# A change to a kernel

A Trainium2 kernel in raw Bass. Each change is traced through the code before it is run; then its result is given, and at the end why.

## The inputs

From the reference program:

~~~python
D_MODEL = 1024
BATCH = 1
SEQ = 256
DEPTH = 2
HEAD_DIM = 64
N_SB = 6
N_DSA = 6
N_IDX = 8
IDX_DIM = 64
TOPK_MAX = 256
N_HG = 4
HG_DK = 128
HG_DV = 64
D_FF = 4 * D_MODEL
ROPE_THETA = 500000.0
ROT_DIM = HEAD_DIM // 4
Q_BLOCK = 128
HG_CHUNK = 64
EPS = 1e-6
F_MIN = 1e-12
NEG = -1e30
W_SB = N_SB * HEAD_DIM
W_DSA = N_DSA * HEAD_DIM
W_HF = N_HG * HG_DK
W_HV = N_HG * HG_DV
IDX_SCALE = (IDX_DIM * N_IDX) ** -0.5
SPLITS = (W_SB, W_SB, W_SB,
          W_DSA, HEAD_DIM, HEAD_DIM,
          N_IDX * IDX_DIM, IDX_DIM, N_IDX,
          W_HF, W_HF, W_HV, W_HV,
          D_MODEL, D_MODEL, D_MODEL)
D_IN = sum(SPLITS)
DEPTH_2 = 1
MEM_LEN = 256
GRID_W = 64
NA_HEADS = D_MODEL // (2 * HEAD_DIM)
NA_WIN_ROWS = 8
NA_WIN_COLS = 16
DIL_PAIRS = ((128, 1), (512, 4), (2048, 16))
DIL_GROUPS = len(DIL_PAIRS)
DIL_HEADS_PER_GROUP = D_MODEL // (4 * HEAD_DIM)
DIL_HEADS = DIL_GROUPS * DIL_HEADS_PER_GROUP
DIL_BLOCK = 128
MEM_HEADS = 4
T5_BUCKETS = 32
T5_MAX_DIST = 1024
def setup_inputs(seed=0):
    out = dict(first_inputs(seed))
    for name, value in second_inputs(seed + 1).items():
        if name != "x":
            out[name + "_2"] = value
    return out
def setup_inputs(seed=0):
    import zlib
    import numpy as np
    out = dict(_drawn_inputs(seed))
    spreads = {}
    factors = {'norm_mix': 3.234,
     'qn_dsa': 5.829,
     'kn_dsa': 6.961,
     'hgrn_lb': 3.562,
     'hgrn_onorm': 4.469,
     'g_mix_2': 8.0,
     'qk_gain_2': 4.251,
     't5_table_2': 4.041,
     'g_mem_2': 8.0,
     'b_r1_2': 64.0,
     'b_r2_2': 34.768,
     'na_rpb_2': 4.558,
     'g_ffn_2': 8.0}
    for name, (base, spread) in spreads.items():
        noise = np.random.default_rng([zlib.crc32(name.encode()), seed]).standard_normal(out[name].shape)
        drawn = base * np.exp(spread * noise) if base else spread * noise
        out[name] = jnp.asarray(drawn.astype(out[name].dtype))
    for name, factor in factors.items():
        out[name] = (out[name] * factor).astype(out[name].dtype)
    return out
~~~

## The kernel

This version passes the check below. Parts that the changes do not touch are left out, as marked.

~~~python
import math
from contextlib import ExitStack
import numpy as np
import concourse.bass as bass
from concourse import mybir
F32 = mybir.dt.float32
U32 = mybir.dt.uint32
ALU = mybir.AluOpType
ACT = mybir.ActivationFunctionType
AX = mybir.AxisListType
P = 128
T = 256
NT = T // P
D = 1024
KD = D // P
DEPTH = 2
HD = 64
EPS = 1e-6
F_MIN = 1e-12
NEG = -1e30
N_SB, N_DSA, N_IDX, N_HG, HG_DV, HG_CHUNK = 6, 6, 8, 4, 64, 64
SPLITS = [("sq", 384), ("sk", 384), ("sv", 384), ("dq", 384), ("dk", 64), ("dv", 64), ("iq", 512),
          ("ik", 64), ("iw", 8), ("hq", 512), ("hf", 512), ("hi", 256), ("hg", 256),
          ("gsb", 1024), ("gdsa", 1024), ("ghg", 1024)]
COL = {}
# ... lines 26 to 29 left out
D_IN = _at
IDX_SCALE = float((64 * N_IDX) ** -0.5)
TOPK = 64
RH = 18
D_FF = 4 * D
NF = D_FF // P
NA_HEADS, DIL_HPG, DIL_G, MEM_HEADS = 8, 4, 3, 4
IN2 = 4096
GRID = 64
N_EXP, N_GRP, EPG = 32, 4, 8
D_EXP = 512
DIL = ((128, 1), (512, 4), (2048, 16))
SLOTS = 4
CAP = 32
QUADS = N_EXP // 4
QCH = 12
MSLOTS = 12
EXP_SLOT = (8, 9, 11, 3, 0, 6, 7, 4, 5, 1, 10, 2)
HALVES = 10
OWN = 11
DMA_SCRATCH = 2048
RING = 6
PAIR_ORDER = (4, 5, 0, 1, 2, 3, 6, 7)
P_ORDER = (3, 4, 5, 7, 6, 0, 1, 2)
PT_NEEDS = (5, 5, 6, 6, 2, 2, 2, 3, 3, 3, 4, 1)
DIL_UNITS, NA_UNITS = 4, 12
PT_GAIN = (0, 0, 1, 1, 2, 2, 2, 3, 3, 3, 4, 5)
PROJ = (("d", 512, 2), ("iq", 512, 2), ("ik", 72, 2), ("kv", 512, 2), ("hi", 256, 2), ("hg", 256, 2), ("sv", 384, 2),
        ("hf", 512, 4), ("hq", 512, 4), ("sk", 384, 3), ("sq", 384, 3))
FM = {n: (n, w - 1) for n, _, w in PROJ[-4:]}
def projections(l):
    return [p for p in PROJ if l == 0 or p[0] != "kv"]
def chunks_of_layer(l):
    c = [(n, "w_mem_kv_2", 0, 0, w) if n == "kv" else (n, "w_in", 0, COL["dq" if n == "d" else n], w)
         for n, w, _ in projections(l)]
    c += [(("g", j), "w_in", 0, COL["gsb"] + 512 * j, 512) for j in range(6)]
    c += [(("br", j), "w_br", 0, 512 * j, 512) for j in range(2)]
    c += [(("wo", j), "w_out", 0, 512 * j, 512) for j in range(2)]
    c += [(("up", j), "w_up", 0, 512 * j, 512) for j in range(8)]
    c += [(("down", c4), "w_down", 256 * c4, 0, 1024) for c4 in range(8)]
    return [((l, key), 0 if key == "kv" else l, name, r0, 8, c0, w) for key, name, r0, c0, w in c]
def chunks_of_block2():
    c = [(("p", j), "w_in_2", 0, 512 * j, 512) for j in P_ORDER]
    c += [(("wo", j), "w_out_2", 0, 512 * j, 512) for j in range(2)]
    return [((2, key), 0, name, r0, 8, c0, w) for key, name, r0, c0, w in c]
def attn_steps(n):
    s = []
    for u in range(n + 3):
        for kind, v in (("dl", u), ("dn", u - 1), ("dt", u - 2), ("dp", u - 3)):
            if 0 <= v < n:
                s.append((kind, v))
    return s
def block2_steps():
    def p(c, i):
        return [("p", c, i, half) for half in range(2)]
    def turns(*pairs):
        return [("pt", c2) for c2 in pairs]
    def unit(u):
        return [st for st in (("dl", u), ("dn", u - 1), ("dt", u - 2), ("dp", u - 3))
                if (st[1] >= NA_UNITS - 8) and st[1] < 16]
    def w(n, i, *ks):
        return [("w", n, i, k) for k in ks]
    s = p(4, 0) + p(4, 1) + [("sg", 1)] + p(5, 0) + p(5, 1) + [("sg", 2)] + turns(4, 5, 6)
    s += p(7, 0) + p(7, 1) + [("sg", 3)] + turns(7, 8, 9) + [("nb",), ("tb",)]
    p6, p0, p1, p2 = [p(c, 0) + p(c, 1) for c in (6, 0, 1, 2)]
    s += [p6[0], ("dl", 0), p6[1], ("dl", 1), ("dn", 0), p6[2], ("dl", 2), ("dn", 1)]
    s += [p6[3], ("dt", 0), p0[0], ("dl", 3), ("dn", 2), p0[1], ("dt", 1), p0[2], ("dp", 0), ("dn", 3), ("dt", 2)]
    s += [p0[3], ("dp", 1), ("dt", 3), ("sg", 4), p1[0], ("dp", 2), p1[1], ("dp", 3)]
    s += [p1[2]] + turns(0, 1) + [p1[3], ("sg", 5)] + p2[:2] + turns(2, 3) + p2[2:] + [("tb",)]
    s += unit(4) + unit(5) + turns(10, 11)
    fill = {6: w(0, 0, 4), 7: w(0, 1, 4), 8: w(0, 0, 5), 9: w(0, 1, 5)}
    for k in range(4):
        fill[10 + 2 * k], fill[11 + 2 * k] = w(0, 0, k), w(0, 1, k)
    for u in range(6, 19):
        four = unit(u)
        s += four[:1] + fill.get(u, []) + four[1:]
    s += w(0, 0, 6) + w(0, 1, 6) + w(1, 0, 4, 5, 0, 1) + w(0, 0, 7) + w(0, 1, 7) + w(1, 0, 2, 3, 6, 7)
    return s + [("th",)] + w(1, 1, 4, 5, 0, 1, 2, 3, 6, 7)
B2 = block2_steps()
WO_FIRST, WO_LAST = 4, 7
PRODUCTS = ("m1", "m4", "m5", "m2", "m7", "m3", "m6")
ADDS = {"m1": ((0, 0, 1), (1, 1, 1)), "m4": ((0, 0, 1), (1, 0, 1)), "m5": ((0, 0, -1), (0, 1, 1)),
        "m2": ((1, 0, 1), (1, 1, -1)), "m7": ((0, 0, 1),), "m3": ((0, 1, 1), (1, 1, 1)), "m6": ((1, 1, 1),)}
DOWN_THERE = (("m7", "m2"), ("m3", "m6"))
UP_ORDER = ("m1", "m5", "m4", "m2", "m6", "m3", "m7")
UP_PLACE = {"m2": ("ux", 0), "m6": ("ux", 1), "m3": ("ux", 2), "m7": ("ux", 3),
            "m1": ("uy", 0), "m5": ("uy", 1), "m4": ("uy", 2)}
UP_ENDS = {"m7": "ux", "m4": "uy"}
LATE_GATES = 4
def mixer_steps():
    gates = iter([("g", m) for m in range(24)])
    def g(n=1):
        return [next(gates) for _ in range(n)]
    s = [("hf", m) for m in range(4)] + [("rt", c) for c in range(9)] + [("hq", m) for m in range(4)]
    s.append(("hp",))
    half = N_IDX // 2
    s += [("ix", 0, j) for j in range(half)] + [("sk", 0)] + [("ix", 0, j) for j in range(half, N_IDX)] + [("tk", 0)]
    s += [("sk", m) for m in (1, 2)] + [("sq", m) for m in range(3)] + [("t5",)]
    s += [("ix", 1, j) for j in range(N_IDX)] + [("tk", 1)]
    s += [("z", c) for c in range(3)] + g(2) + [("ln",)] + g(2)
# ... lines 130 to 144 left out
MIX = mixer_steps()
BESIDE_HEADS = [s[1] for s in MIX[MIX.index(("z", 0)):MIX.index(("u", 2))] if s[0] == "g"]
class Banks:
    def __init__(self, full, free):
        self.full_sem, self.free_sem = full, free
        self.uses, self.fulls = [0] * 8, [0] * 8
        self.turn, self.long_turn, self.ring = 0, 0, RING
        self.at = {}
    def give(self, key, long=False, told=True):
        if long:
            b = RING + self.long_turn % 2
            self.long_turn += 1
        else:
            b = self.turn % self.ring
            self.turn += 1
        self.give_at(key, b, told)
    def give_at(self, key, b, told=True):
        assert key not in self.at, key
        self.at[key] = (b, self.uses[b], self.fulls[b] if told else None)
        self.uses[b] += 1
        self.fulls[b] += told
    def bank(self, key):
        return self.at[key][0]
    def full(self, key):
        b, _, f = self.at[key]
        return self.full_sem[b], f + 1
    def freed(self, key):
        b, u, _ = self.at[key]
        return self.free_sem[b], u + 1
    def before(self, key):
        b, u, _ = self.at[key]
        return self.free_sem[b], u
def build(nc, a, out):
    ctx = ExitStack()
    with ctx:
        ctx.enter_context(nc.allow_non_contiguous_dma(reason="parameter columns of a few KiB"))
        def sb(name, shape, dt=F32):
            return ctx.enter_context(nc.sbuf_tensor(name, shape, dt))
        def sem(name):
            return ctx.enter_context(nc.semaphore(name))
        CW = a["c_main"].shape[1]
        FIRST = P + DEPTH * KD
# ... lines 187 to 191 left out
        REGION = 27584
        region = sb("region", [P, REGION + CW])
        cst = region[:, REGION:REGION + CW]
        class Cutter:
            def __init__(self, tile, end, at=0):
                self.tile, self.end, self.at = tile, end, at
            def cut(self, *dims):
                n = math.prod(dims)
                v = self.tile[:, self.at:self.at + n]
                self.at += n
                assert self.at <= self.end, self.at
                if len(dims) == 2:
                    v = v.rearrange("p (a b) -> p a b", a=dims[0])
                elif len(dims) == 3:
                    v = v.rearrange("p (a b c) -> p a b c", a=dims[0], b=dims[1])
                return v
        CST = Cutter(region, REGION + CW, REGION)
# ... lines 209 to 246 left out
        A = Cutter(region, REGION)
# ... lines 248 to 250 left out
        RT = A.cut(9, T)
        ymul = [Cutter(region, REGION, at_RT + 768 * j).cut(768) for j in range(2)]
        at_R = A.at
        R = A.cut(NT, RH, HD)
        mixT = Cutter(region, REGION, at_R).cut(KD, T)
        E = [Cutter(region, REGION, at_R + 1024 * j).cut(N_HG, T) for j in range(2)]
# ... lines 257 to 284 left out
        M = Cutter(region, REGION)
# ... lines 286 to 295 left out
        C = Cutter(region, REGION)
# ... lines 297 to 299 left out
        def slot_at(j):
            return at_live - 4096 * (HALVES - j)
        assert C.at <= slot_at(6)
        C6, C7 = Cutter(region, slot_at(7), slot_at(6)), Cutter(region, slot_at(8), slot_at(7))
        PT = {c2: C6.cut(2, T) for c2 in (4, 5, 6, 7, 8, 9, 2, 3)}
# ... lines 305 to 308 left out
        def PTt(c):
            return PT[c // 2][:, c % 2, :]
# ... lines 311 to 317 left out
        def prb2(u):
            if u % 3 == 0:
                return (own_flat if u < DIL_UNITS else hT_flat)[:, 0:1536]
            return xn2_flat[:, 0:1536] if u % 3 == 1 else PP[:, 0, 1536:3072]
# ... lines 322 to 324 left out
        def oT2(c):
            if c < 4:
                return PP[:, 0, T * c:T * c + T]
            if c < 6:
                return dil_out[:, T * (c - 4):T * (c - 3)]
            return xn2_flat[:, 1536 + T * (c - 6):1536 + T * (c - 5)]
        X = Cutter(region, REGION)
# ... lines 332 to 350 left out
        S = Cutter(region, at_six + 4096 + P, at_six)
# ... lines 352 to 355 left out
        zeros = S.cut(P)
        overflow = sb("overflow", [1, 8], mybir.dt.int32)
        psum = [ctx.enter_context(nc.psum_tensor(f"bank{b}", [P, 512], F32)) for b in range(8)]
        NA_ROW = NA_HEADS * 15 * 31
        kv_dram = nc.dram_tensor("mem_kv_rows", [P, NT * 512], F32, kind="Internal").ap()
        na_dram = nc.dram_tensor("na_bias_rows", [GRID, NA_ROW], F32, kind="Internal").ap()
        t5_row_dram = nc.dram_tensor("t5_rows", [12, 512], F32, kind="Internal").ap()
        t5_dram = nc.dram_tensor("t5_bias_rows", [12, P, 512], F32, kind="Internal").ap()
        gate_dram = nc.dram_tensor("gate_rows", [N_EXP, T], F32, kind="Internal").ap()
        bank_full = [sem(f"bank{b}_full") for b in range(8)]
        bank_free = [sem(f"bank{b}_free") for b in range(8)]
        slot_full = [sem(f"slot{j}_full") for j in range(MSLOTS)]
        (x_late_loaded, first_half_loaded, down_chunk_used, consts_loaded, x_loaded, first_loaded, eps_set, act_step, dve_step, ss_ready, ffn_squared, ffn_summed,
         rs_ready, diag_ready, log1p_ready, exp_z_ready, sp_ready, sba_ready, head_sums, head_std, R_ready, sig_ready, f_ready,
         logf_ready, level_exponents, level_exps, level_ready, o_sums, o_std, og_ready, rel_used, rowmax_ready,
         exps_ready, probs_ready, probsT_used, gates_ready, mix_ready, hid_ready, lb_shifted, lb_exps,
         mem_loaded, kv_stored, kv_loaded, dense_turned, dense_hT, t5_loaded, t5_masked, t5_stored, t5_copied, bias_loaded, seg_squared, seg_sums, seg_std, seg_normed,
         router_shifted, router_exps, gates_made, gateT_ready, gate_stored, aT_ready, sig2_ready,
         dense_rows, out_stored, na_stored, zeros_set, picks_made, pick_ready, put0_ready, h_rows_ready, overflow_known, experts_up, dense_step, expert_chunk_used, sums_done,
         sums_ready, neg_rs_ready, up_sums_ready, h_sums_ready, m1_copied, last_half_loaded) = [sem(n) for n in (
# ... lines 376 to 378 left out
             "exps_ready probs_ready probsT_used gates_ready mix_ready hid_ready lb_shifted lb_exps "
             "mem_loaded kv_stored kv_loaded dense_turned dense_hT t5_loaded t5_masked t5_stored t5_copied bias_loaded seg_squared seg_sums seg_std seg_normed "
             "router_shifted router_exps gates_made gateT_ready gate_stored aT_ready sig2_ready "
             "dense_rows out_stored na_stored zeros_set "
# ... lines 383 to 386 left out
        NCH = len(chunks)
# ... lines 388 to 397 left out
        def slot(n):
            return ring[:, n % SLOTS, :, :]
        bk = Banks(bank_full, bank_free)
        last_use = [None] * NCH
        def used(chunk, key):
            last_use[chunk_at[chunk]] = bk.full(key)
        def give_turns(l, name, half):
            for j in (2 * half, 2 * half + 1):
                bk.give((l, name, j))
        for l in range(DEPTH):
# ... lines 408 to 422 left out
            for s in MIX:
# ... lines 424 to 437 left out
                elif s[0] == "u":
                    for h in (2 * s[1], 2 * s[1] + 1):
                        bk.give_at((l, "u", h), bk.bank((l, "z", h)))
                elif s[0] == "dl":
                    for hh in range(2):
                        bk.give((l, "dl", s[1], 0, hh))
                elif s[0] == "dt":
                    bk.give((l, "dt", s[1], 0))
                elif s[0] == "dp" and s[1] % 2 == 0:
                    bk.give((l, "pair", s[1] // 2), long=True, told=False)
            for m in range(KD):
# ... lines 449 to 462 left out
            bk.give((l, "ux", 0, 1))
            bk.turn += 2
            for c in range(1, 8):
                for t2 in range(2):
# ... lines 467 to 470 left out
            for j, m in enumerate(PRODUCTS):
                bk.give_at((l, "down", m), RING if j == RING else (bk.turn + j) % RING)
            give_turns(l + 1, "hT", 0)
            for c4 in range(7):
# ... lines 475 to 477 left out
            def __init__(self, tag, first, duos, prb, prT, pair_out):
                self.tag, self.first, self.duos = tag, first, duos
                self.prb, self.prT, self.pair_out = prb, prT, pair_out
            def parts(self, u):
                return [(0, 2), (2, 3)] if len(self.duos[u][0]) == 3 else [(0, 1)]
            def in_parts(self, u):
                return sum(len(d[0]) > 1 for d in self.duos[:u + 1])
        def heads_of(bufs, col):
            return [[b[:, col + HD * hh:col + HD * hh + HD] for b in bufs] for hh in range(2)]
# ... lines 487 to 498 left out
            for i in range(NT):
                if pair < 4:
                    m0 = 2 - 2 * i
                    segs = [(PTt(pair), PTt(4 + pair), heads_of(PPi, 1024 + P * pair))]
                    bias = [[na_bias[:, 2 * pair + hh, m0:m0 + 4, :].rearrange("p m c -> p (m c)")] for hh in range(2)]
                elif pair < 6:
                    c0 = P - P * i
                    segs = [(PTt(8 + 2 * g + pair - 4), PTt(14 + 2 * g + pair - 4),
                             heads_of(PPi, 3072 + 256 * g + P * (pair - 4))) for g in range(DIL_G)]
                    bias = [[dil_rows[:, 0:2, 2 * (pair - 4) + hh, c0:c0 + T], dil_rows[:, 2, 2 * (pair - 4) + hh, c0:c0 + T]]
                            for hh in range(2)]
                else:
                    segs = [(PTt(14 + pair), PTt(16 + pair), heads_of(kvi, 256 + P * (pair - 6)))]
                    bias = [[zero_bias]] * 2
                duos2.append((segs, i, bias))
        att2 = Attention(2, DEPTH * dpl, duos2, prb2, prT2, lambda n: oT2(PAIR_ORDER[n]))
        bk.give((2, "p", P_ORDER[0], 0))
        give_turns(2, "hT", 1)
        bk.give((2, "p", P_ORDER[0], 1))
        used((2, ("p", P_ORDER[0])), (2, "p", P_ORDER[0], 1))
        for st in B2:
            if st[0] == "p" and st[3] == 0:
                bk.give((2,) + st[:3])
                if st[2] == 1:
                    used((2, ("p", st[1])), (2,) + st[:3])
            elif st[0] == "pt":
                bk.give((2,) + st)
            elif st[0] == "dl":
                if st[1] == DIL_UNITS:
                    bk.ring = 4
                for part in range(len(att2.parts(st[1]))):
                    for hh in range(2):
                        bk.give((2, "dl", st[1], part, hh))
            elif st[0] == "dt":
                for g in range(len(duos2[st[1]][0])):
                    bk.give((2, "dt", st[1], g))
            elif st[0] == "dp" and st[1] % 2 == 0:
                bk.give((2, "pair", st[1] // 2), long=True, told=False)
            elif st[0] == "w" and st[3] == WO_FIRST:
                _, n, i, _ = st
                if n == 0:
                    bk.give_at((2, "wo", 0, i), 4 + i)
                else:
                    bk.give((2, "wo", 1, i))
            elif st[0] == "th":
                bk.ring = RING
                give_turns(2, "h2T", 0)
        for n in range(2):
            used((2, ("wo", n)), (2, "wo", n, 1))
        for i in range(NT):
            bk.give((2, "router", i))
        give_turns(2, "h2T", 1)
        bk.give((2, "rank"))
        bk.give_at((2, "gateT"), 7)
        for r in range(4):
            bk.give_at((2, "y", r), 4 + r)
        exp_last, n_used = [], 0
        for q in range(QUADS):
            if q == 0:
                for n in range(2):
                    bk.give_at((2, "xg", 0, n), n)
# ... lines 560 to 567 left out
            if q + 1 < QUADS:
                for n in range(2):
                    bk.give_at((2, "xg", q + 1, n), n)
            bk.give_at((2, "turn", q), 2)
            for n in range(2):
                bk.give_at((2, "eo", q, n), 3 - n)
# ... lines 574 to 577 left out
        ROUNDS = N_EXP // 2
# ... lines 579 to 595 left out
        N_MIX, N_MEM, N_MLP, N_P, N_FFN = (0, 3), 1, (2, 4), 5, 6
        ACT_TURNS = {n: (0, 1) if n in (N_MIX[1], N_P) else (0, 2) for n in range(N_FFN)}
        def hid_done(l, tile):
            return hid_ready, 16 * l + 2 * (tile // 4 + 1)
        def up_weights(l, c):
            w = slot(chunk_at[(l, ("up", c))])
            return [[w[:, 4 * kh:4 * kh + 4, 256 * fh:256 * fh + 256] for kh in range(2)] for fh in range(2)]
        def h_quarters():
            return [[hT[:, 4 * kh:4 * kh + 4, P * i:P * i + P] for i in range(NT)] for kh in range(2)]
        def down_weights(l, c4):
            v = slot(chunk_at[(l, ("down", c4))]).rearrange("p (h t n) f -> p h t n f", h=2, t=2)
            return [[v[:, h, :, n, :] for n in range(2)] for h in range(2)]
        def down_rows(c4):
            v = hid.rearrange("p (h f) (i t) -> p h f i t", h=2, i=NT)
            return [[v[:, h, 2 * c4:2 * c4 + 2, i, :] for h in range(2)] for i in range(NT)]
# ... lines 611 to 633 left out
        def load_expert(queue, q, ex):
            src = a[("w1_2", "w3_2", "w2_2")[q % 3]][0, bass.ds(ex, 1), :, :].rearrange("e (k p) n -> p (e k) n", p=P)
            dst = wslot[q]
            if q % 3 == 2:
                dst = dst.rearrange("p k n -> p (k n)").rearrange("p (k n) -> p k n", k=4)
            queue.dma_start(dst, src).then_inc(slot_full[q], 16)
        def load_expert_chunks(queue):
            for m in range(QUADS * QCH):
                if m >= MSLOTS:
                    queue.wait_ge(*exp_last[m - MSLOTS])
                elif EXP_SLOT[m] in (8, 9):
                    queue.wait_ge(*bk.freed((2, "dl", DIL_UNITS - 1, 1, 1)))
                elif EXP_SLOT[m] == OWN:
                    queue.wait_ge(*bk.full((2, "dt", DIL_UNITS - 1, DIL_G - 1)))
                    queue.wait_ge(seg_sums, len(segments))
                elif EXP_SLOT[m] in (6, 7):
                    queue.wait_ge(*bk.freed((2, "dl", NA_UNITS - 1, 0, 1)))
                elif EXP_SLOT[m] == HALVES:
                    queue.wait_ge(ffn_squared, 2 * NT)
# ... lines 653 to 713 left out
        def _(pool):
# ... lines 715 to 735 left out
            for r in range(2):
                for h in range(NA_HEADS):
                    src = bass.AP(tensor=na_dram.tensor, offset=(h * rows + 5 - r) * cols + 15,
                                  ap=[[NA_ROW - 1, GRID], [cols, 6], [1, GRID]])
                    pool.dma_start(na_bias[64 * r:64 * r + 64, h, :, :], src).then_inc(bias_loaded, 16)
            for h in range(12):
                src = bass.AP(tensor=t5_dram.tensor, offset=h * P * 512 + 127, ap=[[511, P], [1, 384]])
                pool.dma_start(dil_bias[:, h, :], src).then_inc(bias_loaded, 16)
            pool.wait_ge(gateT_ready, 1)
            pool.dma_start(gate_dram, gateT[0:N_EXP, :]).then_inc(gate_stored, 16)
            pool.wait_ge(gate_stored, 16)
        BIASES = 16 * (2 * NA_HEADS + 12)
        @block.tensor
        def _(pe):
            mm, turn = nc.tensor.matmul, nc.tensor.transpose
            def bank_of(key):
                if bk.at[key][1]:
                    pe.wait_ge(*bk.before(key))
                return psum[bk.bank(key)]
            def full(ins, key):
                ins.then_inc(bank_full[bk.bank(key)], 1)
            def arrived(chunk):
                n = chunk_at[chunk]
                pe.wait_ge(*arrive[n])
                return slot(n)
            def wait_freed(keys):
                last = {}
                for k in keys:
                    s, v = bk.freed(k)
                    last[bk.bank(k)] = max(v, last.get(bk.bank(k), 0))
                for b in sorted(last):
                    pe.wait_ge(bank_free[b], last[b])
            def turn_half(n, half):
                src, there, (l, name), _, _, _ = norms[n]
                for w in there[half]:
                    pe.wait_ge(*w)
                for j in (2 * half, 2 * half + 1):
                    b = bank_of((l, name, j))
                    for k in (2 * j, 2 * j + 1):
                        for i in range(NT):
                            c = T * (k % 2) + P * i
                            t = turn(b[:, c:c + P], src[:, i, k * P:(k + 1) * P], ident)
                    full(t, (l, name, j))
            def turned(n, half):
                l, name = norms[n][2]
                wait_freed([(l, name, j) for j in (2 * half, 2 * half + 1)])
            def feature_major(key, w, act, halves=(0, 1)):
                b = bank_of(key) if 0 in halves else psum[bk.bank(key)]
                for k in range(4 * halves[0], 4 * halves[-1] + 4):
                    t = mm(b[:, 0:T], w[:, k, :], act[:, k, :], start=(k == 0), stop=(k == KD - 1))
                if 1 in halves:
                    full(t, key)
            def token_major(key, w, act, i, halves=(0, 1)):
                b, cols = bank_of(key) if 0 in halves else psum[bk.bank(key)], w.shape[2]
                for k in range(4 * halves[0], 4 * halves[-1] + 4):
                    t = mm(b[:, 0:cols], act(k)[:, i * P:(i + 1) * P], w[:, k, :],
                           start=(k == 0), stop=(k == KD - 1))
                if 1 in halves:
                    full(t, key)
            def first_rows(n, keys, w, act):
                turned(n, 0)
                if n == 0:
                    pe.wait_ge(first_half_loaded, 16)
                token_major(keys[0], w, act, 0, (0,))
                turn_half(n, 1)
                token_major(keys[1], w, act, 1, (0,))
                turned(n, 1)
                if n == 0:
                    pe.wait_ge(*arrive[0])
                for i in range(NT):
                    token_major(keys[i], w, act, i, (1,))
            def h_tile(k):
                return hT[:, k, :]
            def raw_tile(k):
                return hR[:, k, :]
            def attention(at, kind, u):
                segs, i, _ = at.duos[u]
                U = at.first + u
                if kind == "dl":
                    for part, (g0, g1) in enumerate(at.parts(u)):
                        b = [bank_of((at.tag, "dl", u, part, hh)) for hh in range(2)]
                        for g in range(g0, g1):
                            q, kk, _ = segs[g]
                            for hh in range(2):
                                r = slice(HD * hh, HD * hh + HD)
                                t = mm(b[hh][:, T * (g - g0):T * (g - g0) + T], q[r, i * P:(i + 1) * P], kk[r, :],
                                       start=True, stop=True)
                                if g == g1 - 1:
                                    full(t, (at.tag, "dl", u, part, hh))
                elif kind == "dt":
                    pe.wait_ge(probs_ready, U + 1)
                    p = at.prb(u)
                    for g in range(len(segs)):
                        b = bank_of((at.tag, "dt", u, g))
                        for hh in range(2):
                            for kt in range(NT):
                                c = T * (len(segs) * hh + g) + P * kt
                                t = turn(b[:, T * hh + P * kt:T * hh + P * kt + P], p[:, c:c + P], ident)
                        full(t, (at.tag, "dt", u, g))
                elif kind == "dp":
                    key = (at.tag, "pair", u // 2)
                    b = bank_of(key) if u % 2 == 0 else psum[bk.bank(key)]
                    wait_freed([(at.tag, "dt", u, g) for g in range(len(segs))])
                    last = NT * len(segs) - 1
                    for g, (_, _, v) in enumerate(segs):
                        for kt in range(NT):
                            n = NT * g + kt
                            for hh in range(2):
                                c = 2 * T * g + T * hh + P * kt
                                t = mm(b[HD * hh:HD * hh + HD, i * P:(i + 1) * P], v[hh][kt], at.prT[U % 2][:, c:c + P],
                                       start=(n == 0), stop=(n == last))
                    t.then_inc(probsT_used, 1)
            pe.wait_ge(first_loaded, 16)
            for l in range(DEPTH):
# ... lines 850 to 870 left out
                for s in MIX:
# ... lines 872 to 907 left out
                    elif kind == "u":
# ... lines 909 to 911 left out
                        for hh in range(2):
                            L = sbL[:, 2 * c + hh, :]
# ... lines 914 to 1000 left out
                def up_product(c, t2, m):
                    (a11, a12), (a21, a22) = up_weights(l, c)
                    s = [up_sums[c % 2][:, j] for j in range(4)]
                    left, right = {"m1": (a11, b11), "m2": (a12, b21), "m3": (s[3], b22), "m4": (a22, h_sums[:, 3]),
                                   "m5": (s[0], h_sums[:, 0]), "m6": (s[1], h_sums[:, 1]), "m7": (s[2], h_sums[:, 2])}[m]
                    name, place = UP_PLACE[m]
                    b = psum[bk.bank((l, name, c, t2))][:, P * place:P * place + P]
                    for k in range(4):
                        t = mm(b, left[:, k, P * t2:P * t2 + P], right[:, k, :], start=(k == 0), stop=(k == 3))
                    if m in UP_ENDS:
                        full(t, (l, UP_ENDS[m], c, t2))
# ... lines 1012 to 1103 left out
            def spin(b, n):
                for _ in range(n):
                    mm(psum[b][:, :], ident, oT2_rows, start=True, stop=True)
# ... lines 1107 to 1126 left out
            def turn_tables():
                pe.wait_ge(gates_made, 1)
                b = bank_of((2, "gateT"))
                for i in range(NT):
                    t = turn(b[0:N_EXP, i * P:(i + 1) * P], fine[2][:, i, :], ident)
                full(t, (2, "gateT"))
            def turn_puts(q):
                pe.wait_ge(put0_ready, q + 1)
                b = bank_of((2, "put", q))
                for i in range(NT):
                    t = turn(b[:, P * i:P * i + P], pick[:, i, :], ident)
                full(t, (2, "put", q))
            def gather(q):
                pe.wait_ge(pick_ready, q + 1)
                for n in range(2):
                    key = (2, "xg", q, n)
                    b = bank_of(key)
                    for k in range(4):
                        for i in range(NT):
                            t = mm(b[:, P * k:P * k + P], x_rows[:, i, 2 * n + k // 2, k % 2, :],
                                   pick[:, i, :], start=(i == 0), stop=(i == NT - 1))
                    full(t, key)
            def expert_chunk(m):
                pe.wait_ge(*exp_arrive[m])
                j = EXP_SLOT[m % MSLOTS]
                if j == HALVES:
                    return [two_halves[e // 2][:, e % 2, :] for e in range(4)]
                four = wslot[j].rearrange("p k n -> p (k n)").rearrange("p (e f) -> p e f", e=4)
                return [four[:, e, :] for e in range(4)]
            def scatter(q, n):
                pe.wait_ge(*bk.freed((2, "eo", q, n)))
                for i in range(NT):
                    key = (2, "y", 2 * i + n)
                    b = bank_of(key) if q == 0 else psum[bk.bank(key)]
                    t = mm(b[:, :], put[:, P * i:P * i + P], yslot[:, 512 * n:512 * n + 512],
                           start=(q == 0), stop=(q == QUADS - 1))
                    if q == QUADS - 1:
                        t.then_inc(sums_done, 1)
            gather(0)
            for q in range(QUADS):
# ... lines 1167 to 1193 left out
                outs = [bank_of((2, "eo", q, n)) for n in range(2)]
                wait_freed([(2, "turn", q)])
                for c in range(4):
                    if q == QUADS - 1 and c in (1, 2):
# ... lines 1198 to 1257 left out
        def _(act):
            A_ = nc.scalar.activation
            steps = [0]
            def link(ins):
                ins.then_inc(act_step, 1)
                steps[0] += 1
                act.wait_ge(act_step, steps[0])
            def read(key):
                act.wait_ge(*bk.full(key))
                return psum[bk.bank(key)]
            def free(ins, key):
                ins.then_inc(bank_free[bk.bank(key)], 1)
            def norm(n):
                src, there, (l, name), gain, dst, junk = norms[n]
# ... lines 1272 to 1300 left out
            def seg_sqrt(j):
                nh = segments[j][2]
                act.wait_ge(seg_sums, j + 1)
                A_(seg_sd[:, :, 0:nh], seg_ss[:, :, 0:nh], ACT.Sqrt, bias=eps_c, scale=1.0 / HD).then_inc(seg_std, 1)
            def attention(at, kind, u):
                segs, i, _ = at.duos[u]
                U, w = at.first + u, T * len(at.duos[u][0])
                if kind == "dl":
                    if len(at.parts(u)) > 1:
                        act.wait_ge(rowmax_ready, at.in_parts(u))
                    for hh in range(2):
                        if len(at.parts(u)) == 1:
                            act.wait_ge(*bk.freed((at.tag, "dl", u, 0, hh)))
                        p = at.prb(u)[:, w * hh:w * hh + w]
                        t = A_(p, p, ACT.Exp, bias=nmax[:, U % 3, hh:hh + 1], scale=1.0 if len(segs) > 1 else -1.0,
                               accum_out=esum[:, U % 3, hh:hh + 1])
                    t.then_inc(exps_ready, 1)
                elif kind == "dt":
                    if U >= 2:
                        act.wait_ge(probsT_used, U - 1)
                    for g in range(len(segs)):
                        key = (at.tag, "dt", u, g)
                        free(A_(at.prT[U % 2][:, 2 * T * g:2 * T * g + 2 * T], read(key)[:, :], ACT.Copy), key)
                elif kind == "dp" and u % 2 == 1:
                    act.wait_ge(probsT_used, U + 1)
                    key = (at.tag, "pair", u // 2)
                    free(A_(at.pair_out(u // 2), psum[bk.bank(key)][:, 0:T], ACT.Copy), key)
# ... lines 1328 to 1439 left out
            def projected(c, i):
                free(A_(PP[:, i, 512 * c:512 * c + 512], read((2, "p", c, i))[:, :], ACT.Copy, scale=rs[:, N_P, i:i + 1]),
                     (2, "p", c, i))
# ... lines 1443 to 1459 left out
            def ffn_rows(j):
                b = read((2, "h2T", j))
                A_(dst[:, 2 * j, :], b[:, 0:T], ACT.Copy, scale=gain[:, 2 * j:2 * j + 1])
                free(A_(dst[:, 2 * j + 1, :], b[:, T:2 * T], ACT.Copy, scale=gain[:, 2 * j + 1:2 * j + 2]), (2, "h2T", j))
# ... lines 1464 to 1508 left out
        def _(dve):
            V = nc.vector
            steps = [0]
            def link(ins):
                ins.then_inc(dve_step, 1)
                steps[0] += 1
                dve.wait_ge(dve_step, steps[0])
            def read(key):
                dve.wait_ge(*bk.full(key))
                return psum[bk.bank(key)]
            def free(ins, key):
                ins.then_inc(bank_free[bk.bank(key)], 1)
            def own(key):
                dve.wait_ge(*bk.freed(key))
            def bc(ap, dims):
                return ap.broadcast_to([P] + dims)
# ... lines 1525 to 1545 left out
            def turned_rows(n, j):
                _, _, (l, name), gain, dst, _ = norms[n]
                b = read((l, name, j))
                V.tensor_scalar(dst[:, 2 * j, :], b[:, 0:T], gain[:, 2 * j:2 * j + 1], None, ALU.mult)
                free(V.tensor_scalar(dst[:, 2 * j + 1, :], b[:, T:2 * T], gain[:, 2 * j + 1:2 * j + 2], None, ALU.mult),
                     (l, name, j))
                if n in N_MLP:
                    up_row_sums(l, j // 2)
            def seg_sum(j):
                buf, col, nh, g, sc, c = segments[j]
                w = nh * HD
                dve.wait_ge(seg_squared, j + 1)
                src = (squares if j else mem_squares)[:, 0:NT * w].rearrange("p (i h d) -> p i h d", i=NT, h=nh)
                V.tensor_reduce(seg_ss[:, :, 0:nh], src, AX.X, ALU.add).then_inc(seg_sums, 1)
            def seg_norm(j):
                buf, col, nh, g, sc, c = segments[j]
                dve.wait_ge(seg_std, j + 1)
                link(V.reciprocal(seg_r[:, :, 0:nh], seg_sd[:, :, 0:nh]))
                if sc != 1.0:
                    link(V.tensor_scalar(seg_r[:, :, 0:nh], seg_r[:, :, 0:nh], sc, None, ALU.mult))
                v = buf[:, :, col:col + nh * HD].rearrange("p i (h d) -> p i h d", h=nh)
                for i in range(NT):
                    t = V.tensor_tensor(v[:, i], v[:, i], bc(seg_r[:, i, 0:nh].unsqueeze(2), [nh, HD]), ALU.mult)
                t.then_inc(seg_normed, 1)
            def attention(at, kind, u):
                segs, i, bias = at.duos[u]
                U, w, p = at.first + u, T * len(at.duos[u][0]), at.prb(u)
                parts = at.parts(u)
                if kind == "dl":
                    if u >= 3:
                        for g in range(len(at.duos[u - 3][0])):
                            dve.wait_ge(*bk.full((at.tag, "dt", u - 3, g)))
                    if U >= 3:
                        dve.wait_ge(exps_ready, U - 2)
                    if len(parts) == 1:
                        for hh in range(2):
                            key = (at.tag, "dl", u, 0, hh)
                            free(V.tensor_tensor_reduce(out=p[:, w * hh:w * hh + w], in0=read(key)[:, 0:T], in1=bias[hh][0],
                                                        scale=-1.0, scalar=3.0e38, op0=ALU.add, op1=ALU.min,
                                                        accum_out=nmax[:, U % 3, hh:hh + 1]), key)
                        return
                    for part, (g0, g1) in enumerate(parts):
                        for hh in range(2):
                            key = (at.tag, "dl", u, part, hh)
                            o_, z = p[:, w * hh + T * g0:w * hh + T * g1], read(key)[:, 0:T * (g1 - g0)]
                            if g1 - g0 == 2:
                                o_, z = [v.rearrange("p (g t) -> p g t", g=2) for v in (o_, z)]
                            free(V.tensor_tensor_reduce(out=o_, in0=z, in1=bias[hh][part], scale=1.0, scalar=-3.0e38,
                                                        op0=ALU.add, op1=ALU.max,
                                                        accum_out=mx[:, U % 3, hh, part:part + 1]), key)
                    for part in range(len(parts)):
                        for hh in range(2):
                            own((at.tag, "dl", u, part, hh))
                    V.tensor_reduce(nmax[:, U % 3, :], mx[:, U % 3, :, 0:len(parts)], AX.X, ALU.max, negate=True
                                    ).then_inc(rowmax_ready, 1)
                elif kind == "dn":
                    dve.wait_ge(exps_ready, U + 1)
                    link(V.reciprocal(rsum[:, U % 3, :], esum[:, U % 3, :]))
                    for hh in range(2):
                        t = V.tensor_scalar(p[:, w * hh:w * hh + w], p[:, w * hh:w * hh + w],
                                            rsum[:, U % 3, hh:hh + 1], None, ALU.mult)
                    t.then_inc(probs_ready, 1)
# ... lines 1608 to 1624 left out
            def up_weight_sums(l, c):
                dve.wait_ge(*arrive[chunk_at[(l, ("up", c))]])
                (a11, a12), (a21, a22) = up_weights(l, c)
                s1, s2, s3, s4 = [up_sums[c % 2][:, j] for j in range(4)]
                link(V.tensor_tensor(s1, a21, a22, ALU.add))
                V.tensor_tensor(s3, a11, a21, ALU.subtract)
                link(V.tensor_tensor(s2, s1, a11, ALU.subtract))
                V.tensor_tensor(s4, a12, s2, ALU.subtract).then_inc(up_sums_ready, 1)
# ... lines 1633 to 1678 left out
            for l in range(DEPTH):
# ... lines 1680 to 1714 left out
                dve.wait_ge(*bk.full((l, "rsb")))
                rsb = psum[bk.bank((l, "rsb"))][:, 0:T].unsqueeze(1)
                for k in (0, 4):
                    t = V.tensor_tensor(hT[:, k:k + 4, :], hR[:, k:k + 4, :], bc(rsb, [4, T]), ALU.mult)
# ... lines 1719 to 1728 left out
                for s in MIX:
# ... lines 1730 to 1741 left out
                    elif kind == "ln":
                        for c in range(3):
                            dve.wait_ge(log1p_ready, l * 3 + c + 1)
                            for h in (2 * c, 2 * c + 1):
                                L = sbL[:, h, :]
# ... lines 1747 to 1842 left out
                    elif kind == "on":
# ... lines 1844 to 1847 left out
                        V.tensor_tensor(og.rearrange("p h d -> p (h d)"), og.rearrange("p h d -> p (h d)"),
                                        hgs.rearrange("p i f -> p (i f)"), ALU.mult).then_inc(og_ready, 1)
                    elif kind in ("dl", "dn"):
                        attention(dsa[l], kind, s[1])
                dve.wait_ge(gates_ready, l + 1)
# ... lines 1853 to 1875 left out
                for c in range(8):
                    for t2 in range(2):
                        up_corners(l, c, t2)
                    if c < 6:
                        up_weight_sums(l, c + 2)
                    else:
                        down_sums(l, c - 6)
                for c4 in range(2, 8):
                    down_sums(l, c4)
                dve.wait_ge(neg_rs_ready, l + 1)
                for m in PRODUCTS:
                    b = read((l, "down", m))
                    for i, n, sign in ADDS[m]:
                        xs = x[:, i, 512 * n:512 * n + 512]
                        by = (rs[:, N_MLP[l], :] if sign > 0 else neg_rs)[:, i:i + 1]
                        t = V.scalar_tensor_tensor(out=xs, in0=b[:, :], scalar=by, in1=xs, op0=ALU.mult, op1=ALU.add)
                    free(t, (l, "down", m))
                    own((l, "down", m))
            norm(N_P)
            dve.wait_ge(rs_ready, N_P + 1)
            link(V.memset(zero_bias, 0.0))
            for st in B2:
                if st[0] == "p" and st[3] == 1 and P_ORDER.index(st[1]) % 2 == 1:
                    _, c, i, _ = st
                    free(V.tensor_scalar(PP[:, i, 512 * c:512 * c + 512], read((2, "p", c, i))[:, :],
                                         rs[:, N_P, i:i + 1], None, ALU.mult), (2, "p", c, i))
                elif st[0] == "sg":
                    seg_sum(st[1])
                    seg_norm(st[1])
                elif st[0] == "nb":
                    dve.wait_ge(bias_loaded, BIASES)
                    nb = na_bias.rearrange("p h m c -> p (h m) c")
                    link(V.tensor_tensor(nb, nb, bc(nawin.unsqueeze(1), [6 * NA_HEADS, GRID]), ALU.add))
                elif st[0] == "pt" and st[1] % 2 == 1:
                    c2 = st[1]
                    src = read((2, "pt", c2))[:, :].rearrange("p (j t) -> p j t", j=2)
                    free(V.tensor_scalar(PT[c2], src, qkg[:, PT_GAIN[c2]:PT_GAIN[c2] + 1], None, ALU.mult), (2, "pt", c2))
                elif st[0] in ("dl", "dn"):
                    if st == ("dl", 6):
                        dve.wait_ge(*bk.full((2, "p", P_ORDER[-1], 1)))
                    attention(att2, st[0], st[1])
            for n in range(2):
                for i in range(NT):
                    xs = x[:, i, 512 * n:512 * n + 512]
                    free(V.tensor_tensor(xs, read((2, "wo", n, i))[:, :], xs, ALU.add), (2, "wo", n, i))
                    if n and not i:
                        _, _, _, gain, dst, _ = norms[N_FFN]
                        b = read((2, "h2T", 1))
                        V.tensor_scalar(dst[:, 2, :], b[:, 0:T], gain[:, 2:3], None, ALU.mult)
                        free(V.tensor_scalar(dst[:, 3, :], b[:, T:2 * T], gain[:, 3:4], None, ALU.mult), (2, "h2T", 1))
            _, _, _, gain, dst, _ = norms[N_FFN]
            def ffn_rows(j):
                b = read((2, "h2T", j))
                V.tensor_scalar(dst[:, 2 * j, :], b[:, 0:T], gain[:, 2 * j:2 * j + 1], None, ALU.mult)
                free(V.tensor_scalar(dst[:, 2 * j + 1, :], b[:, T:2 * T], gain[:, 2 * j + 1:2 * j + 2], None, ALU.mult),
                     (2, "h2T", j))
            dve.wait_ge(ffn_squared, 2 * NT)
            V.tensor_reduce(ss[:, N_FFN, :], ss_ffn, AX.X, ALU.add).then_inc(ffn_summed, 1)
            ffn_rows(3)
            dve.wait_ge(ss_ready, N_FFN + 1)
            V.reciprocal(rs[:, N_FFN, :], sd[:, N_FFN, :]).then_inc(rs_ready, 1)
            dve.wait_ge(rs_ready, N_FFN + 1)
            for i in range(NT):
                free(V.scalar_tensor_tensor(out=rl[:, i, :], in0=read((2, "router", i))[:, 0:36],
                                            scalar=rs[:, N_FFN, i:i + 1], in1=rbias, op0=ALU.mult, op1=ALU.add),
                     (2, "router", i))
            own((2, "router", 0))
            own((2, "router", 1))
            gl, fl = rl[:, :, 0:N_GRP], rl[:, :, N_GRP:36]
            gd, fd = bc(desc[:, N_EXP - N_GRP:].unsqueeze(1), [NT, N_GRP]), bc(desc.unsqueeze(1), [NT, N_EXP])
            def top(out_, vals, down, n, mxv, tmp):
                link(V.tensor_reduce(mxv, vals, AX.X, ALU.max))
                link(V.tensor_tensor(tmp, vals, bc(mxv, [NT, n]), ALU.is_equal))
                link(V.tensor_tensor(tmp, tmp, down, ALU.mult))
                link(V.tensor_reduce(one[11], tmp, AX.X, ALU.max))
                link(V.tensor_tensor(out_, tmp, bc(one[11], [NT, n]), ALU.is_equal))
# ... lines 1952 to 1969 left out
            def picks_of_quad(q):
                if q:
                    dve.wait_ge(*bk.full((2, "put", q - 1)))
                for i in range(NT):
                    t = V.tensor_tensor(pick[:, i, :].rearrange("p (e s) -> p e s", e=4), bc(slot_no.unsqueeze(1), [4, CAP]),
                                        bc(fine[0][:, i, 4 * q:4 * q + 4].unsqueeze(2), [4, CAP]), ALU.is_equal)
                t.then_inc(pick_ready, 1)
            def puts_of_quad(q):
                dve.wait_ge(pick_ready, q + 1)
                dve.wait_ge(*bk.full((2, "xg", q, 1)))
                for i in range(NT):
                    t = V.tensor_tensor(pick[:, i, :].rearrange("p (e s) -> p e s", e=4),
                                        pick[:, i, :].rearrange("p (e s) -> p e s", e=4),
                                        bc(fine[5][:, i, 4 * q:4 * q + 4].unsqueeze(2), [4, CAP]), ALU.mult)
                t.then_inc(put0_ready, 1)
            def rows_of_quad(q):
                for n in range(2):
                    key = (2, "xg", q, n)
                    free(V.tensor_tensor(xg[:, 4 * n:4 * n + 4, :], read(key)[:, :].rearrange("p (k s) -> p k s", k=4),
                                         bc(g_rows[:, 4 * n:4 * n + 4].unsqueeze(2), [4, P]), ALU.mult), key)
# ... lines 1990 to 2007 left out
            for q in range(QUADS):
                dve.wait_ge(experts_up, q + 1)
                key = (2, "up", q, 0)
                free(V.tensor_tensor(quad_hid, psum[bk.bank(key)][:, :], quad_hid, ALU.mult), key)
                own(key)
                if q == 0:
# ... lines 2014 to 2028 left out
            for r in range(4):
# ... lines 2030 to 2032 left out
                free(V.scalar_tensor_tensor(out=x_out[:, i, 512 * n:512 * n + 512], in0=xs, scalar=sd[:, N_FFN, i:i + 1],
                                            in1=psum[bk.bank(key)][:, :], op0=ALU.mult, op1=ALU.add), key)
            dve.wait_ge(overflow_known, 1)
            more = dve.value_load(overflow[0:1, 0:1], min_val=0, max_val=1)
# ... lines 2037 to 2057 left out
def host_parameters(v):
    def col(w):
        return w.reshape(-1, P).T
    def row(w):
        return np.broadcast_to(w.reshape(1, -1), (P, w.size))
    dead = [col(v["hgrn_lb"]), row(v["qn_dsa"]), row(v["kn_dsa"]), row(v["hgrn_onorm"])]
    wr = np.concatenate([v["w_r1_2"][0], v["w_r2_2"][0]], axis=1)
    g_rows = v["g_ffn_2"].reshape(4, P, 2).transpose(1, 0, 2).reshape(P, KD)
    live = [col(v["norm_mix"]), col(v["norm_mlp"]), col(v["g_mix_2"]), col(v["g_mem_2"]), col(v["g_ffn_2"]), g_rows,
            np.tile(v["qk_gain_2"].reshape(6, HD).T, (2, 1)), row(v["b_r1_2"]), row(v["b_r2_2"]),
            wr.reshape(KD, P, 36).transpose(1, 0, 2).reshape(P, KD * 36)]
    return dead, live
# ... lines 2070 to 2105 left out
_INS = ['x', 'norm_mix', 'w_in', 'qn_dsa', 'kn_dsa', 'hgrn_lb', 'hgrn_onorm', 'w_br_sb', 'w_br_dsa', 'w_br_hgrn',
        'w_out', 'norm_mlp', 'w_up', 'w_down', 'mem_2', 'g_mix_2', 'w_in_2', 'qk_gain_2', 'na_rpb_2', 't5_table_2',
        'g_mem_2', 'w_mem_kv_2', 'w_out_2', 'g_ffn_2', 'w_r1_2', 'b_r1_2', 'w_r2_2', 'b_r2_2', 'w1_2', 'w3_2', 'w2_2']
def kernel(**inputs):
    import concourse.bacc as bacc
    from concourse.bass_utils import run_bass_kernel_spmd
    nc = bacc.Bacc("TRN2", target_bir_lowering=False, num_devices=1, dynamic_dma_scratch_size=DMA_SCRATCH)
    arrays, aps = {}, {}
    for name, value in list((n, inputs[n]) for n in _INS) + list(host_constants({n: np.asarray(inputs[n]) for n in _INS}).items()):
        arrays[f"in_{name}"] = np.ascontiguousarray(value)
        aps[name] = nc.dram_tensor(f"in_{name}", value.shape, F32, kind="ExternalInput").ap()
    out = nc.dram_tensor("out_0", [1, T, D], F32, kind="ExternalOutput").ap()
    build(nc, aps, out)
    result = run_bass_kernel_spmd(nc, [arrays], core_ids=[0])
    return result.results[0]["out_0"]
~~~

## The check

Each version is built for the chip and then run in the instruction-level simulator with its race detector on. The run must end, and the outputs must be finite and agree with the reference within bounds. A version can fail by a data race, a semaphore race, a deadlock, NaN or inf, wrong values, a read of memory that it has not written, or a refusal by the build. The simulator fills memory that was never written with NaN and refuses most reads of bytes that still belong to an earlier tile.

## Change 1, to the kernel above

~~~diff
--- before.py
+++ after.py
@@ -90,13 +90,13 @@
     def w(n, i, *ks):
         return [("w", n, i, k) for k in ks]
     s = p(4, 0) + p(4, 1) + [("sg", 1)] + p(5, 0) + p(5, 1) + [("sg", 2)] + turns(4, 5, 6)
-    s += p(7, 0) + p(7, 1) + [("sg", 3)] + turns(7, 8, 9) + [("nb",), ("tb",)]
+    s += p(7, 0) + p(7, 1) + [("sg", 3)] + turns(7, 8, 9) + [("tb",)]
     p6, p0, p1, p2 = [p(c, 0) + p(c, 1) for c in (6, 0, 1, 2)]
-    s += [p6[0], ("dl", 0), p6[1], ("dl", 1), ("dn", 0), p6[2], ("dl", 2), ("dn", 1)]
-    s += [p6[3], ("dt", 0), p0[0], ("dl", 3), ("dn", 2), p0[1], ("dt", 1), p0[2], ("dp", 0), ("dn", 3), ("dt", 2)]
-    s += [p0[3], ("dp", 1), ("dt", 3), ("sg", 4), p1[0], ("dp", 2), p1[1], ("dp", 3)]
-    s += [p1[2]] + turns(0, 1) + [p1[3], ("sg", 5)] + p2[:2] + turns(2, 3) + p2[2:] + [("tb",)]
-    s += unit(4) + unit(5) + turns(10, 11)
+    s += [p6[0], p6[1], ("dl", 0), p6[2], ("dl", 1), ("dn", 0), p6[3], ("dl", 2), ("dn", 1)]
+    s += [p0[0], ("dt", 0), p0[1], ("dl", 3), ("dn", 2), p0[2], ("dt", 1), p0[3], ("dp", 0), ("dn", 3), ("dt", 2)]
+    s += [p1[0], ("dp", 1), ("dt", 3), p1[1], ("sg", 4), ("nb",), ("dp", 2), p1[2], ("dp", 3)]
+    s += turns(0, 1) + [p1[3], ("sg", 5)] + p2[:2] + turns(2, 3) + p2[2:3] + turns(10, 11) + p2[3:] + [("tb",)]
+    s += unit(4) + unit(5)
     fill = {6: w(0, 0, 4), 7: w(0, 1, 4), 8: w(0, 0, 5), 9: w(0, 1, 5)}
     for k in range(4):
         fill[10 + 2 * k], fill[11 + 2 * k] = w(0, 0, k), w(0, 1, k)
@@ -526,6 +526,7 @@
             elif st[0] == "dl":
                 if st[1] == DIL_UNITS:
                     bk.ring = 4
+                    bk.turn = bk.bank((2, "p", P_ORDER[-1], 1)) + 1
                 for part in range(len(att2.parts(st[1]))):
                     for hh in range(2):
                         bk.give((2, "dl", st[1], part, hh))
~~~

### Trace

1. The hunks in order.
 - Hunk 1a: `("nb",)` leaves its place ahead of unit 0 of block 2 and now stands after `("sg", 4)`. It touches `na_bias`, `nawin`, and the wait on `bias_loaded`.
 - Hunk 1b: the `p6`, `p0`, `p1` halves shift by one place against the `dl/dn/dt/dp` steps of units 0 to 3. This touches the order of ring banks and `PP` chunks 6, 0, 1.
 - Hunk 1c: `("sg", 4)` moves after `p1[1]`. `turns(10, 11)` moves from after `unit(5)` to between `p2[2]` and `p2[3]`, touching `PT[10]`, `PT[11]` and two banks.
 - Hunk 2: at `("dl", 4)`, with `bk.ring = 4`, `bk.turn` becomes the bank of `(2,"p",2,1)` plus 1. This touches banks 0 to 3 and, as the turn runs on, the ring banks given after `("th",)`.

2. Bank turns, counted from r0 at the first B2 give. p4 takes r0, r1; p5 r2, r3; pt4 to pt6 r4 to r6; p7 r7, r8; pt7 to pt9 r9 to r11. In the new order p(6,0) takes r12, dl0 has two parts times two heads for r13 to r16, p(6,1) r17, dl1 r18 to r21, dl2 r22 to r25, p(0,0) r26, dt0 r27 to r29, dl3 r30 to r33, p(0,1) r34, dt1 r35 to r37, dt2 r38 to r40, p(1,0) r41, dt3 r42 to r44, p(1,1) r45, pt0 and pt1 r46, r47, p(2,0) r48, pt2 and pt3 r49, r50, p(2,1) r51, pt10 and pt11 r52, r53.

3. Can an open half-accumulated bank be handed out again before its second half? p(6,1) opens r17 and closes with `p6[3]`, after dl1. Its bank returns at r23, inside dl2, which stands later. p(0,0) at r26 returns at r32 in dl3, after `p0[1]`. p(0,1) at r34 returns at r40 in dt2, after `p0[3]`. p(1,0) at r41 returns at r47, after `p1[1]`. p(1,1) at r45 returns at r51, after `p1[3]`. p(2,1) at r51 is open while r52, r53 are taken, and the ring is not revisited before `p2[3]`. Each reuse has `pe.wait_ge(*bk.before(key))`. No cycle on the banks.

4. The ring of four. `bk.turn` is any value from 1 to 6, and `b = self.turn % self.ring` lies in 0 to 3. `give_at` takes its counts from `self.uses[b]` and `self.fulls[b]`, so the wait values follow the bank whatever the start. The earlier users of these banks precede dl4 in B2 on PE, and their readers precede dl4 on DVE. The last, p(2,1), is freed by DVE since `P_ORDER.index(2)` is 7, odd, and that step is ahead of dl4. Closed by `before`.

5. The segment counts. `PT_NEEDS` is 5 for pt0 and pt1, 6 for pt2 and pt3, 4 for pt10, 1 for pt11. In the new order sg4 precedes `turns(0, 1)`, sg5 precedes `turns(2, 3)`, and sg3 precedes pt10. DVE waits `seg_squared, j + 1` in the same order 1 to 5. The ACT square is left out, but sg4 now stands after all four `p0` halves and sg5 after all `p1` halves, so the source rows exist.

6. V operands of dp0. It reads `PP` columns 3072 onward, chunks 6 and 7, both token tiles. `p6[3]` precedes dp0 by many steps. dl3's four banks r30 to r33 include those of r12 to r15, already passed. The bank of p(6,1), r17, is retaken at r23 in dl2 after a wait on its free, so its copy is complete before dp0. For p(6,0), r12 is retaken at r18. Ordered.

7. `turns(10, 11)` before `p2[3]`. `p2[3]` reads `hT` for k 4 to 7. Do `PT[10]` or `PT[11]` share bytes with `hT`? The lines after `PT = {c2: C6.cut(2, T) ...}` are left out, so this cannot be settled and carries no weight in the verdict. The `hT_flat` overwrite by unit 6 still waits `bk.full((2, "p", P_ORDER[-1], 1))`, which stands for `p2[3]`.

8. `("nb",)`, first for `na_bias` itself. Units 0 to 3 are pairs 4 and 5, which use `dil_rows`. Pair 0 starts at unit 4. `nb` now stands before `("dp", 2)`, ahead of dl4, and `link(...)` makes DVE wait for its own write. `na_bias` gets its window in time.

9. What else went with `nb`? Its handler opens with `dve.wait_ge(bias_loaded, BIASES)`, and `BIASES = 16 * (2 * NA_HEADS + 12)` = 16 * 28 = 448. The 28 DMAs are 16 into `na_bias` and 12 into `dil_bias[:, h, :]`, each with `.then_inc(bias_loaded, 16)`. So this wait also covered the dilated table.

10. Who reads the dilated table first? dl0 on DVE: pair 4, i = 0, c0 = 128, `bias[hh][0]` = `dil_rows[:, 0:2, hh, 128:384]`, taken as `in1` of `tensor_tensor_reduce`. The shape 3 groups by 4 heads by 384 columns matches the 12 rows of 384 of `dil_bias`. The view's definition is left out, but no printed DVE step of block 2 makes a separate copy from one to the other.

11. Does another wait order dl0 after those DMAs? Before dl0 in B2, DVE runs `free` of p steps (bank_full waits), `sg` 1 to 3 (`seg_squared`, `seg_std`) and odd `pt` (bank_full). Inside dl0, u = 0 skips the `dt` waits, and U = `DEPTH * dpl` brings only `exps_ready, U - 2`, followed by `read(key)`. `("tb",)` has no branch in the DVE loop. All these semaphores come from PE or ACT work, and none of the printed chains leads to `bias_loaded`. The pool queue only issues the DMAs, and the Trainium skill says completion is known only from the full semaphore count. After the change the DVE's printed wait on `bias_loaded` comes after dl0, dl1, dl2 and dl3, all four of the table's readers.

12. Could early timing save it? The table DMAs may well have landed by then, which would leave the values right. A race detector asks for an ordering through a semaphore, and the printed lines hold none. If the data were late, stale or unwritten bytes would be read, which is the same missing order.

13. The expert loads into slots 8 and 9 still wait `bk.freed((2, "dl", 3, 1, 1))`, which comes after DVE's last bias read of unit 3. No second fault there.

14. Weighing: bank turns, ring change and segment counts close. The `PT[10]` placement is open but unseen. The definite fault is that the write of `dil_bias` by pool DMAs and its read by DVE in dl0 have lost their only printed ordering with the move of `nb`. The forecast is a data race reported at unit 0, with a small remainder for a wait in unseen lines.

Verdict before the run: it fails with a data race (chance of passing: 8 in 100).

### Result

The version failed with a data race.

~~~text
RaceCondition: Single-core race (core 0)
READ(region) without proper synchronization with prior op WRITE(region) that updates bias_loaded to 272, but this READ only waited on bias_loaded >= 0. The prior op is SDMA packets on SWDGE queue 0 (qPoolDynamic) engines 0,1,2,3,4,5,6,7,8,9,10,11,12,13,14,15 (#24 on engine 0).
Prior Instruction I-552 :  PL DMACopy out=[dt.float32@region_set+22312:[[31474, 128], [1, 384]]] in=[dt.float32@t5_bias_rows_set+127:[[511, 128], [1, 384]]] queue=qPoolDynamic mode=Copy oob_is_err=True cce_op=AluOpType.bypass single_packet=False ant_dge_precooked=False  update:S[bias_loaded]+=16
Current Instruction I-9397 : DVE TENSOR_TENSOR_REDUCE_ADD_MAX wait:S[bank0_full]>=69 out=[dt.float32@own_slot_set:[[4096, 128], [1, 512]], dt.float32@small_set+179:[[512, 128], [1, 1]]] in=[dt.float32@bank0_set:[[512, 128], [1, 512]], dt.float32@region_set+22440:[[31474, 128], [1536, 2], [1, 256]], -300000000000000000000000000000000000000, 1] isa_opcode=175 verify=True op_name=TENSOR_TENSOR_REDUCE_ADD_MAX rd1_en=True subdim=0 shape=CustomDveShape.STT imm2=0.0 row=2 perf_max=0 stateful=False 
~~~

## Trying a fix

Steps 9 to 11 found this. 272 = 16 * 17 is the first `dil_bias` DMA, I-552 at region+22312. I-9397 reads region+22440, which is c0 = 128 further, in `("dl", 0)`, having waited for `bias_loaded` >= 0. The repair must put the full count, 448, ahead of that read while `("nb",)` keeps its later place.

~~~diff
--- before.py
+++ after.py
@@ -1913,4 +1913,6 @@
                     free(V.tensor_scalar(PT[c2], src, qkg[:, PT_GAIN[c2]:PT_GAIN[c2] + 1], None, ALU.mult), (2, "pt", c2))
                 elif st[0] in ("dl", "dn"):
+                    if st == ("dl", 0):
+                        dve.wait_ge(bias_loaded, BIASES)
                     if st == ("dl", 6):
                         dve.wait_ge(*bk.full((2, "p", P_ORDER[-1], 1)))
~~~

All 28 increments of 16 are counted before the first table read, so units 0 to 3 on DVE are ordered by the same engine's wait. The old order also waited for 448 ahead of unit 0, so a deadlock is unlikely; the later wait in `("nb",)` is met already. What remains is a second fault hidden behind this one, above all in the placement of `PT[10]` and `PT[11]` or in left-out steps on ACT. Chance of passing: 84 in 100.

The patched version failed with a data race.

~~~text
RaceCondition: Single-core race (core 0)
READ(region) without proper synchronization with prior op WRITE(region) that updates slot9_full to 16, but this READ only waited on slot9_full >= 0. The prior op is SDMA packets on HWDGE queue of SP (qSPDynamicHW) engines 0,1,2,3,4,5,6,7,8,9,10,11,12,13,14,15 (#115 on engine 0).
Prior Instruction I-248 :  SP DMACopy wait:S[bank2_free]>=73 out=[dt.float32@region_set+26408:[[31474, 128], [1024, 4], [1, 1024]]] in=[dt.float32@in_w1_2_set+131072:[[1024, 128], [524288, 4], [1, 1024]]] queue=qSPDynamicHW mode=Copy oob_is_err=True cce_op=AluOpType.bypass single_packet=False ant_dge_precooked=True  update:S[slot9_full]+=16
[cut]
~~~

### A second try, on top of the first

The first fault is gone and one that it hid shows. I-248 on SP fills slot 9, region+26408 to 30503, after bank2_free >= 73. The reading instruction is cut. A printed slot-9 load waits only for `bk.freed((2, "dl", DIL_UNITS - 1, 1, 1))`. Its 4096 columns reach past `REGION` = 27584 into the constants. Before the change `("nb",)` read `nawin` ahead of unit 0; moved by the change's line with `("sg", 4), ("nb",)`, it reads after dl3 has freed that bank. So the read is likely that of `nawin`, whose place is left out. Loads into slots 8 and 9 must also wait until `("nb",)` is done. `seg_sums` at `len(segments)` gives that: `("sg", 5)` follows the link of `("nb",)` on DVE. Waiting there keeps `("nb",)` late.

~~~diff
--- before.py
+++ after.py
@@ -645,4 +645,5 @@
                 elif EXP_SLOT[m] in (8, 9):
                     queue.wait_ge(*bk.freed((2, "dl", DIL_UNITS - 1, 1, 1)))
+                    queue.wait_ge(seg_sums, len(segments))
                 elif EXP_SLOT[m] == OWN:
                     queue.wait_ge(*bk.full((2, "dt", DIL_UNITS - 1, DIL_G - 1)))
~~~

The load into slot 9 now follows the link of `("nb",)` through `seg_sums`, so its write comes after the window's read. The third expert load, into `OWN`, already waits for the same count, and no step up to `("sg", 5)` uses an expert, so a deadlock is unlikely. The risks are that the cut reader is another one, and that the early `turns(10, 11)` hide a further fault. Chance of passing: 80 in 100.

The patched version passed the check.

The run confirms that the two waits remove both reported races; the patched version was not run on a chip. That the cut reader was the read of `nawin` was a guess at left-out lines, and the pass fits it without proving it. The patch adds more order than needed: loads into slots 8 and 9 now wait for `("sg", 5)`, not only `("nb",)`, and give up their overlap with the steps between. The message names only slot 9; the place of slot 8 is left out, so that its load must wait too, as the second try says, is not shown.

## Why change 1 failed

Two rules decide the case. The first is the Trainium skill's DMA page: only the full semaphore count says that the data has landed. Before the change `("nb",)` stood ahead of `p6[0]`, so its wait for `BIASES` also covered the table's readers. A chip could read the table early. Whether it would at this distance is not run.

The second is that a load into reused bytes must be ordered after the last read of all that those bytes hold. The free count of the last `dl` bank of unit 3, raised by DVE, stood for the reads of the dilated table and, while `("nb",)` ran ahead of unit 0 on DVE, for whatever `("nb",)` reads as well. With `("nb",)` behind unit 3, that count says nothing of it.

The trace in hindsight. The forecast and the first cause were right; steps 9 to 11 decided them.

Step 13's "No second fault there" is false. It checked the loads into slots 8 and 9 only against the bias reads of unit 3, and the run after the first try reported a race on slot 9. The step did not ask what else the moved `("nb",)` reads; that this is `nawin` in those bytes stays likely, since its place is left out.

Step 4 is false in "their readers precede dl4 on DVE": ACT reads some of these banks, as its `dt` copies show. `before(key)` still closes the reuse.

Step 7 left `PT[10]` beside `hT` open because of left-out lines. The patched version keeps `turns(10, 11)` there and passed, which settles it for the simulator only. Step 10 assumed that `dil_rows` views `dil_bias`; the two region offsets in the first message confirm it.

To carry over. When a step that holds a DMA wait is moved later in a schedule, list every buffer which that semaphore's full count covers, and check that the first reader of each still comes after that wait or after another that covers its data. Then list what the step itself reads, and check that each load which reuses those bytes is still ordered after those reads.
